# A change to a kernel

A Trainium2 kernel in Tile. Each change is traced through the code before it is run; then its result is given, and at the end why.

## The inputs

From the reference program:

~~~python
D_MODEL = 1024
BATCH = 1
SEQ = 512
DEPTH = 1
SB_HEADS = 8
SB_HEAD_DIM = 64
SB_WIDTH = SB_HEADS * SB_HEAD_DIM
Q_BLOCK = 128
RW_HEADS = 8
RW_HEAD_DIM = 64
RW_WIDTH = RW_HEADS * RW_HEAD_DIM
DECAY_LORA = 64
ICLR_LORA = 64
GATE_LORA = 128
GN_EPS = 64e-5
D_FF = 4 * D_MODEL
PLE_DIM = 256
NORM_EPS = 1e-6
SB_COLS = 3 * SB_WIDTH
RW_COLS = 3 * RW_WIDTH + DECAY_LORA + ICLR_LORA + GATE_LORA
GATE_COLS = 2 * D_MODEL
IN_COLS = SB_COLS + RW_COLS + GATE_COLS
kernel_name = "hybrid_stickbreak_rwkv7_gated_block"
_drawn_inputs = setup_inputs
def setup_inputs(seed: int = 0) -> dict:
    key = jax.random.key(seed)
    ks = jax.random.split(key, 26)
    nrm = lambda k, shape, fan_in: jax.random.normal(k, shape, jnp.float32) * (fan_in ** -0.5)
    gain = lambda k, shape: 1.0 + 0.02 * jax.random.normal(k, shape, jnp.float32)
    L = DEPTH
    return {
        "x": jax.random.normal(ks[0], (BATCH, SEQ, D_MODEL), jnp.float32),
        "p": jax.random.normal(ks[1], (DEPTH, BATCH, SEQ, PLE_DIM), jnp.float32),
        "attn_norm_g": gain(ks[2], (L, D_MODEL)),
        "w_in": nrm(ks[3], (L, D_MODEL, IN_COLS), D_MODEL),
        "shift_mu": jax.random.uniform(ks[4], (L, RW_COLS), jnp.float32, 0.0, 1.0),
        "decay_w0": jax.random.uniform(ks[5], (L, RW_WIDTH), jnp.float32, -3.0, 1.0),
        "decay_w2": 0.5 * nrm(ks[6], (L, DECAY_LORA, RW_WIDTH), DECAY_LORA),
        "iclr_a0": 0.1 * jax.random.normal(ks[7], (L, RW_WIDTH), jnp.float32),
        "iclr_a2": 0.5 * nrm(ks[8], (L, ICLR_LORA, RW_WIDTH), ICLR_LORA),
        "gate_g2": nrm(ks[9], (L, GATE_LORA, RW_WIDTH), GATE_LORA),
        "k_k": 0.85 + 0.02 * jax.random.normal(ks[10], (L, RW_WIDTH), jnp.float32),
        "k_a": gain(ks[11], (L, RW_WIDTH)),
        "r_k": 0.1 * jax.random.normal(ks[12], (L, RW_HEADS, RW_HEAD_DIM), jnp.float32),
        "ln_x_w": gain(ks[13], (L, RW_WIDTH)),
        "ln_x_b": 0.01 * jax.random.normal(ks[14], (L, RW_WIDTH), jnp.float32),
        "w_up_sb": nrm(ks[15], (L, SB_WIDTH, D_MODEL), SB_WIDTH),
        "w_up_rw": nrm(ks[16], (L, RW_WIDTH, D_MODEL), RW_WIDTH),
        "w_out": nrm(ks[17], (L, D_MODEL, D_MODEL), D_MODEL),
        "mlp_norm_g": gain(ks[18], (L, D_MODEL)),
        "w_ff1": nrm(ks[19], (L, D_MODEL, D_FF), D_MODEL),
        "w_ff2": nrm(ks[20], (L, D_FF, D_MODEL), D_FF),
        "ple_norm_g": gain(ks[21], (L, D_MODEL)),
        "w_ple_gate": nrm(ks[22], (L, D_MODEL, D_MODEL), D_MODEL),
        "w_ple_proj": nrm(ks[23], (L, PLE_DIM, D_MODEL), PLE_DIM),
        "final_norm_g": gain(ks[24], (D_MODEL,)),
    }
def setup_inputs(seed=0):
    import zlib
    import numpy as np
    out = dict(_drawn_inputs(seed))
    spreads = {}
    factors = {'attn_norm_g': 4.111,
     'decay_w2': 4.08,
     'iclr_a0': 4.384,
     'k_k': 200.0,
     'k_a': 8.0,
     'ln_x_w': 200.0,
     'ln_x_b': 200.0,
     'mlp_norm_g': 23.814,
     'ple_norm_g': 200.0,
     'final_norm_g': 23.02,
     'p': 16.207,
     'w_ple_gate': 34.358,
     'w_ple_proj': 16.116}
    for name, (base, spread) in spreads.items():
        noise = np.random.default_rng([zlib.crc32(name.encode()), seed]).standard_normal(out[name].shape)
        drawn = base * np.exp(spread * noise) if base else spread * noise
        out[name] = __import__('jax').numpy.asarray(drawn.astype(out[name].dtype))
    for name, factor in factors.items():
        out[name] = (out[name] * factor).astype(out[name].dtype)
    return out
~~~

## The kernel

This version passes the check below. Parts that the changes do not touch are left out, as marked.

~~~python
from contextlib import ExitStack, nullcontext
from itertools import cycle, islice
import numpy as np
import concourse.bass as bass
import concourse.tile as tile
from concourse import mybir
from concourse._compat import with_exitstack
F32 = mybir.dt.float32
F32R = mybir.dt.float32r
BF16 = mybir.dt.bfloat16
AF = mybir.ActivationFunctionType
ALU = mybir.AluOpType
PSUM = bass.MemoryType.PSUM
DRAM = bass.MemoryType.DRAM
P = 128
T = 512
D = 1024
KT = D // P
HP = 4
C = 64
NC = T // C
CP = NC // 2
DECAY = float(np.exp(-0.5))
NORM_EPS = 1e-6
GN_EPS = 64e-5
COLS = {}
_n = 0
for _name, _w in (("attn_g", 8), ("mlp_g", 8), ("ple_g", 8), ("final_g", 8), ("mu", 14), ("w0", 4), ("a0", 4),
                  ("k_k", 4), ("k_a", 4), ("r_k", 4), ("ln_w", 4), ("ln_b", 4)):
    COLS[_name] = _n
    _n += _w
NCOLS = _n
U_PLE, U_QKV, U_RW, U_GSB, U_GRW, U_UPSB, U_UPRW, U_OUT, U_FF1, U_FF2, U_GATE = range(11)
UNITS = {U_PLE: 2, U_QKV: 12, U_RW: 14, U_GSB: 8, U_GRW: 8, U_UPSB: 4, U_UPRW: 4, U_OUT: 8, U_FF1: 32, U_FF2: 32, U_GATE: 8}
U_S12, U_S3, U_S4 = range(11, 14)
UBASE = {}
_n = 0
for _u, _w in UNITS.items():
    UBASE[_u] = _n
    _n += _w
NUNITS = _n
SEVEN = {(1, 2), (2, 0), (2, 2), (3, 0), (3, 2)}
EARLY = (1, 3)
FF2_FROM = {0: 0, 1: 2, 3: 6, 5: 6, 6: 2}
K_ID, K_ONE, K_STRICT, K_INCL, K_B8, K_O8, K_S8, K_BO8, K_BO, K_TRI, K_NEG, K_CAUS = range(12)
def make_consts():
    i = np.arange(P)
    parts = {}
    parts[K_ID] = np.eye(P)
    blk = (i[:, None] // 64 == i[None, :] // 64).astype(np.float64)
    parts[K_BO] = blk
    parts[K_ONE] = np.full((P, P), 1.0 / D)
    parts[K_TRI] = -(i[:, None] >= i[None, :]).astype(np.float64)
    parts[K_NEG] = -np.ones((P, P))
    s, t = i[:, None] % C, np.arange(C)[None, :]
    parts[K_STRICT] = (s < t).astype(np.float64)
    parts[K_INCL] = (s <= t).astype(np.float64)
    j = np.arange(32)[None, :]
    parts[K_B8] = (i[:, None] % 32 // 8 == j // 8).astype(np.float64)
    parts[K_O8] = 1.0 - parts[K_B8]
    parts[K_S8] = (i[:, None] % 8 == np.arange(8)[None, :]).astype(np.float64)
    parts[K_BO8] = (i[:, None] // 8 == i[None, :] // 8).astype(np.float64)
    parts[K_CAUS] = np.where(i[:, None] >= i[None, :], -1e30, 0.0)
    off, n = {}, 0
    for k in sorted(parts):
        off[k] = n
        n += parts[k].shape[1]
    return np.ascontiguousarray(np.concatenate([parts[k] for k in sorted(parts)], 1).astype(np.float32)), off
CONSTS, COFF = make_consts()
NCONST = COFF[K_BO]
PADX = 504
PAD = 156
@with_exitstack
def tile_block(ctx: ExitStack, tc: tile.TileContext, xT, xt, pT, wts, lora, cols_d, gfin_d, consts_d, out, dbg=None):
    nc = tc.nc
    act, dve, pool, pe, sync = nc.scalar, nc.vector, nc.gpsimd, nc.tensor, nc.sync
    HALVES = (slice(0, 64), slice(64, 128))
    def r32(ap):
        return ap.bitcast(F32)
    const = ctx.enter_context(tc.tile_pool(name="const", bufs=1))
    wpool = ctx.enter_context(tc.tile_pool(name="wpool", bufs=3))
    dpool = ctx.enter_context(tc.tile_pool(name="dpool", bufs=1, space=DRAM))
    ple_d = dpool.tile([P, T // P, 512], F32, name="ple_d")
    o_sb = dpool.tile([P, HP, T], F32, name="o_sb")
    gates = dpool.tile([P, 2 * KT, T], F32, name="gates")
    upsb = dpool.tile([P, KT, T], F32, name="upsb")
    cst = const.tile([P, NCONST], F32, name="cst")
    cols = const.tile([P, NCOLS], F32, name="cols")
    bones = const.tile([P, P], F32R, name="bones")
    omm = const.tile([P, 14], F32, name="omm")
    const.tile([P, PAD], F32, name="pad")
    st2 = const.tile([P, 6, 4], F32, name="st2")
    lora_w = const.tile([P, 1024], F32, name="lora_w")
    w2a2, g2 = lora_w[:, 0:512], lora_w[:, 512:1024]
    def cc(k, w):
        return cst[:, COFF[k]:COFF[k] + w]
    ident, onesd = cc(K_ID, P), cc(K_ONE, P)
    def col(name, i):
        return cols[:, COLS[name] + i:COLS[name] + i + 1]
    LNEXP = "natural_log_exp_and_others"
    act.preload_act_table_set(LNEXP)
    seq = []
    for hp in range(HP):
        seq += [(U_QKV, hp), (U_QKV, 4 + hp), (U_QKV, 8 + hp)]
    seq += [(U_RW, 12), (U_RW, 13)]
    def mixes(hp):
        return [(U_RW, 4 + hp), (U_RW, hp), (U_RW, 8 + hp)]
    FILL = [mixes(1) + [(U_GSB, 0), (U_GSB, 1)], mixes(2) + [(U_GSB, 2), (U_GSB, 3)], mixes(3) + [(U_GSB, 4), (U_GSB, 5)],
            [(U_GSB, 6), (U_GSB, 7)] + [(U_GRW, m) for m in range(4)],
            [(U_GRW, m) for m in range(4, 8)] + [(U_UPSB, m) for m in range(4)]]
    seq += mixes(0) + sum(FILL, [])
    seq += [(U_UPRW, m) for m in range(4)]
    seq += [(U_OUT, m) for m in range(8)]
    seq += [(U_PLE, 0)]
    for qd in range(4):
        for kp in range(4):
            if (qd, kp) in SEVEN:
                seq += [(U_FF1, qd * 8 + kp), (U_S12, qd, kp), (U_S3, qd, kp), (U_S4, qd, kp)]
            else:
                seq += [(U_FF1, qd * 8 + kp), (U_FF1, qd * 8 + kp + 4)]
        seq += [(U_FF2, qd, i, p_) for i in range(7) for p_ in range(2)]
    seq += [(U_PLE, 1)]
    seq += [(U_GATE, m) for m in range(8)]
    ready, loaded, sums12 = {}, [], {}
    state = {"i": 0, "used": 0, "due": 0}
    AHEAD = 3
    homes = {}
    sources = {}
    changed = {}
    sP4 = {}
    def unit(i):
        if seq[i][0] == U_FF2:
            return wts[UBASE[U_FF2] + seq[i][1] * 8 + FF2_FROM[seq[i][2]] + seq[i][3]]
        if seq[i][0] == U_S12:
            return wts[UBASE[U_FF1] + seq[i][1] * 8 + seq[i][2] + 4]
        return wts[UBASE[seq[i][0]] + seq[i][1]]
    def load_to(n):
        while len(loaded) < min(n, len(seq)):
            i = len(loaded)
            loaded.append(None)
            if seq[i] not in sources and seq[i][0] not in (U_S3, U_S4):
                loaded[i] = wpool.tile([P, 1024], F32, name="w_raw", bufs=4)
                sync.dma_start(out=loaded[i], in_=unit(i))
    def four_sums(i):
        load_to(i + 1)
        a, b = loaded[i - 1], loaded[i]
        x = sums12[seq[i][1:]] = sP4["pool"].tile([P, 3, 512], F32, name="s124")
        dve.tensor_tensor(out=x[:, 0], in0=b[:, 0:512], in1=b[:, 512:1024], op=ALU.add)
        dve.tensor_tensor(out=x[:, 1], in0=x[:, 0], in1=a[:, 0:512], op=ALU.subtract)
        dve.tensor_tensor(out=b[:, 0:512], in0=a[:, 0:512], in1=b[:, 0:512], op=ALU.subtract)
        dve.tensor_tensor(out=x[:, 2], in0=a[:, 512:1024], in1=x[:, 1], op=ALU.subtract)
    def made(i):
        kind = seq[i][0]
        if seq[i] in sources:
            return sources[seq[i]]()
        if kind == U_S12:
            four_sums(i)
            return sums12[seq[i][1:]][:, 0:2].rearrange("p s x -> p (s x)")
        if kind == U_S3:
            return loaded[i - 1]
        if kind == U_S4:
            return sums12.pop(seq[i][1:])[:, 2]
        if seq[i] in changed:
            changed[seq[i]](loaded[i])
        return loaded[i]
    def fetch_to(n, ahead=0):
        while state["i"] < min(n, len(seq)):
            i = state["i"]
            state["i"] += 1
            load_to(i + 1 + ahead)
            raw = made(i)
            if seq[i] in homes:
                hi, lo = homes[seq[i]]()
            elif seq[i][0] == U_S4:
                hi = wpool.tile([P, 512], F32R, name="w_hi4", bufs=1)
                lo = wpool.tile([P, 512], F32R, name="w_lo4", bufs=1)
            else:
                hi = wpool.tile([P, 1024], F32R, name="w_hi")
                lo = wpool.tile([P, 1024], F32R, name="w_lo")
            with tc.issue_after(state["hx"]) if seq[i] == (U_FF1, 4) else nullcontext():
                state["cast"] = act.copy(out=hi, in_=raw).ins
            dve.tensor_tensor(out=lo, in0=raw, in1=r32(hi), op=ALU.subtract)
            ready.setdefault(seq[i], []).append((hi, lo))
    def weights(*u):
        assert seq[state["used"]] == u, (seq[state["used"]], u)
        state["used"] += 1
        fetch_to(state["used"])
        state["due"] = 3
        return ready[u].pop(0)
    def mm3(ps, w, base, rhs, k, first, last, t=slice(0, T), skip=False):
        hi, lo = w
        xh, xl = rhs
        wh, wl = hi[:, base + k * P:base + (k + 1) * P], lo[:, base + k * P:base + (k + 1) * P]
        pe.matmul(ps, wh, xh[:, k, t], start=first, stop=False, skip_group_check=skip)
        pe.matmul(ps, wh, xl[:, k, t], start=False, stop=False, skip_group_check=skip)
        pe.matmul(ps, wl, xh[:, k, t], start=False, stop=last, skip_group_check=skip)
        step()
    def step():
        state["due"] -= 1
        if state["due"] == 0:
            fetch_to(state["used"] + AHEAD - 1, 1)
    def rows3(ps, w, rhs, tt, k, first, last, cs=slice(0, 512)):
        xh, xl = (r[:, :, tt * P:(tt + 1) * P] for r in rhs)
        for j in range(2):
            wh, wl = (p_.rearrange("p (j f) -> p j f", j=2)[:, j, cs] for p_ in w)
            pe.matmul(ps, xh[:, k + j], wh, start=first and j == 0, stop=False, skip_group_check=True)
            pe.matmul(ps, xh[:, k + j], wl, start=False, stop=False, skip_group_check=True)
            pe.matmul(ps, xl[:, k + j], wh, start=False, stop=last and j == 1, skip_group_check=True)
            step()
    def product(ps, w, rhs, nk=KT, base=0, t=slice(0, T)):
        for k in range(nk):
            mm3(ps, w, base, rhs, k, k == 0, k == nk - 1, t)
    def product_steps(ps, w, rhs):
        for k in range(KT):
            mm3(ps, w, 0, rhs, k, k == 0, k == KT - 1)
            yield
    def split(hi, lo, src):
        act.copy(out=hi, in_=src)
        state["lo"] = dve.tensor_tensor(out=lo, in0=src, in1=r32(hi), op=ALU.subtract).ins
    def sum_squares(pool_, src, k, ssum):
        if k == 0:
            act.activation(out=ssum, in_=src, func=AF.Square)
            return
        sq = pool_.tile([P, T], F32, name="sq", bufs=2)[:, 0:src.shape[-1]]
        act.activation(out=sq, in_=src, func=AF.Square)
        if k == 1:
            dve.scalar_tensor_tensor(out=ssum, in0=sq, scalar=NORM_EPS * D / P, in1=ssum, op0=ALU.add, op1=ALU.add)
        else:
            dve.tensor_tensor(out=ssum, in0=ssum, in1=sq, op=ALU.add)
    def root(r, n, v):
        vi, ri = v.bitcast(mybir.dt.int32), r.bitcast(mybir.dt.int32)
        dve.tensor_scalar(out=ri, in0=vi, scalar1=1, scalar2=None, op0=ALU.logical_shift_right)
        dve.tensor_scalar(out=ri, in0=ri, scalar1=-1.0, scalar2=float(0x5f3759df), op0=ALU.mult, op1=ALU.add)
        for _ in range(3):
            dve.tensor_tensor(out=n, in0=r, in1=r, op=ALU.mult)
            dve.scalar_tensor_tensor(out=n, in0=n, scalar=-0.5, in1=v, op0=ALU.mult, op1=ALU.mult)
            dve.scalar_tensor_tensor(out=r, in0=n, scalar=1.5, in1=r, op0=ALU.add, op1=ALU.mult)
    def newton(r, n, vh, eng):
        eng.tensor_scalar(out=n, in0=r, scalar1=r, scalar2=vh, op0=ALU.mult, op1=ALU.mult)
        return eng.tensor_scalar(out=r, in0=n, scalar1=1.5, scalar2=r, op0=ALU.add, op1=ALU.mult)
    def rsqrt(r, nt, src):
        act.activation(out=r, in_=src, func=AF.Ln)
        act.activation(out=r, in_=r, func=AF.Exp, scale=-0.5)
        square = act.activation(out=nt, in_=r, func=AF.Square)
        dve.scalar_tensor_tensor(out=nt, in0=nt, scalar=-0.5, in1=src, op0=ALU.mult, op1=ALU.mult)
        dve.scalar_tensor_tensor(out=r, in0=nt, scalar=1.5, in1=r, op0=ALU.add, op1=ALU.mult)
        return square
    def rstd_of(pool_, ps, ssum, r=None):
        n = ssum.shape[-1]
        pe.matmul(ps, onesd, ssum, start=True, stop=True)
        if r is None:
            r = pool_.tile([P, T], F32, name="rstd", bufs=2)[:, 0:n]
        nt = pool_.tile([P, T], F32, name="nt", bufs=1)[:, 0:n]
        state["square"] = rsqrt(r, nt, ps)
        return r
    pr = ctx.enter_context(tc.tile_pool(name="pr", bufs=1, side="right"))
    o_rw = pr.tile([P, HP, T], F32, name="o_rw")
    orw = []
    sP = ctx.enter_context(ExitStack())
    pa = sP.enter_context(tc.tile_pool(name="pa", bufs=1))
    psm = ctx.enter_context(tc.tile_pool(name="psm", bufs=2, space=PSUM))
    with ExitStack() as sA:
        h_hi = pa.tile([P, KT, T], F32R, name="h_hi")
        h_lo = pa.tile([P, KT, T], F32R, name="h_lo")
        h = (h_hi, h_lo)
        rs = pa.tile([P, T], F32, name="rs")
        def drive(*parts):
            parts = [list(p_) for p_ in parts]
            todo = [[n, g_, 0] for n, g_ in parts if n]
            while todo:
                t = min(todo, key=lambda x: (x[2] + 0.5) / x[0])
                t[2] += 1
                if next(t[1], "end") == "end":
                    todo.remove(t)
        t12 = pa.tile([P, T], F32, name="t12")
        t13 = pa.tile([P, T], F32, name="t13")
        def mixed(i, dst):
            w = weights(U_RW, i)
            ps = psm.tile([P, T], F32, name="ps_m")
            yield from product_steps(ps, w, h)
            u = pa.tile([P, T], F32, name="u", tag="gg", bufs=2)
            dve.tensor_tensor(out=u, in0=ps, in1=rs, op=ALU.mult)
            act.activation(out=dst, in_=u, func=AF.Copy, scale=omm[:, i:i + 1])
            dve.scalar_tensor_tensor(out=dst[:, 1:T], in0=u[:, 0:T - 1], scalar=col("mu", i),
                                     in1=dst[:, 1:T], op0=ALU.mult, op1=ALU.add)
        mix = {}
        def mixed_unit(i):
            mix[i] = pa.tile([P, T], F32, name="mix", bufs=4)
            yield from mixed(i, mix[i])
        def early_mixes():
            yield from mixed(12, t12)
            yield from mixed(13, t13)
            for u in mixes(0):
                yield from mixed_unit(u[1])
        with ExitStack() as s1:
            p1 = s1.enter_context(tc.tile_pool(name="p1", bufs=2))
            ps1 = s1.enter_context(tc.tile_pool(name="ps1", bufs=2, space=PSUM))
            def ps_z():
                return ps1.tile([P, T], F32, name="ps_z", bufs=5)
            ZB = [0, 512, 1024, 896]
            ZN = [512, 384, 256, 128]
            BANKS = [(0, 512), (512, 512), (1024, 256)]
            warm = p1.tile([P, T], BF16, name="warm", tag="sp")
# ... lines 304 to 308 left out
            ssum = p1.tile([P, T], F32, name="ssum", tag="wl")
            raws = [wpool.tile([P, 1024], F32, name="w_raw", bufs=4) for _ in range(2)]
            first_w = [[wpool.tile([P, 1024], F32R, name=n) for n in ("w_hi", "w_lo")] for _ in range(2)]
            xs_in = {}
            def first_weights(i, part):
                cs = slice(part * 512, part * 512 + 512)
                sync.dma_start(out=raws[i][:, cs], in_=unit(i)[:, cs])
                split(first_w[i][0][:, cs], first_w[i][1][:, cs], raws[i][:, cs])
            def first_x(k):
                x_in = p1.tile([P, 2, T], F32, name="x_in", tag=("sp", "sph", "spl", "wh")[k // 2]) if k % 2 == 0 else xs_in[k - 1][0]
                sync.dma_start(out=x_in[:, k % 2, :], in_=xT[:, k, :])
                xs_in[k] = x_in, x_in[:, k % 2, :]
                act.activation(out=h_hi[:, k, :], in_=xs_in[k][1], func=AF.Copy, scale=col("attn_g", k))
                dve.scalar_tensor_tensor(out=h_lo[:, k, :], in0=xs_in[k][1], scalar=col("attn_g", k), in1=r32(h_hi[:, k, :]),
                                         op0=ALU.mult, op1=ALU.subtract)
# ... lines 324 to 340 left out
            first = p1.tile([P, 4 * P], F32, name="first", tag="sums", bufs=1)
            sync.dma_start(out=first, in_=consts_d[:, NCONST:NCONST + 4 * P])
            tri, neg = (p1.tile([P, P], F32R, name=n, bufs=1) for n in ("tri", "neg"))
            ident_b, caus_b = (p1.tile([P, P], BF16, name=n, bufs=1) for n in ("ident_b", "caus_b"))
            def c1(k):
                return first[:, COFF[k] - NCONST:COFF[k] - NCONST + P]
            heads, late = {}, []
            qls = [[p1.tile([P, T], F32R, name=f"ql{n}{hh}", bufs=1) for hh in range(2)] for n in range(2)]
# ... lines 349 to 351 left out
            def projected(hp, i, ps):
                if i == 0:
                    t = p1.tile([P, T], F32, name="qT", tag="qkv", bufs=3)
                    dve.scalar_tensor_tensor(out=t, in0=ps, scalar=0.125, in1=rs, op0=ALU.mult, op1=ALU.mult)
                    qq = [p1.tile([P, T], F32R, name=f"qq{hh}") for hh in range(2)]
# ... lines 357 to 362 left out
                elif i == 1:
                    t = p1.tile([P, T], F32, name="kT", tag="qkv", bufs=3)
                    dve.tensor_tensor(out=t, in0=ps, in1=rs, op=ALU.mult)
                    kk = [p1.tile([P, T], F32R, name=f"kk{hh}") for hh in range(2)]
# ... lines 367 to 370 left out
                else:
                    t = p1.tile([P, T], F32, name="vT", tag="qkv", bufs=3)
                    dve.tensor_tensor(out=t, in0=ps, in1=rs, op=ALU.mult)
                    late.append([3, hp, t])
            def token_major(hp, t):
                ps = psm.tile([P, T], F32, name="ps_m")
                for j in range(4):
                    pe.transpose(out=ps[:, j * P:(j + 1) * P], in_=t[:, j * P:(j + 1) * P], identity=ident)
                vv = p1.tile([P, 4, 2, 2, 64], F32R, name="vv")
                ps4 = ps.rearrange("p (j h d) -> p j h d", j=4, h=2)
                act.copy(out=vv[:, :, :, 0, :], in_=ps4)
                dve.tensor_tensor(out=vv[:, :, :, 1, :], in0=ps4, in1=r32(vv[:, :, :, 0, :]), op=ALU.subtract)
                heads[hp] += [vv, p1.tile([P, T], F32, name="oo", bufs=1)]
            def projections(hp, which=range(3)):
                for i in which:
                    w = weights(U_QKV, i * 4 + hp)
                    ps = psm.tile([P, T], F32, name="ps_m") if (hp, i) > (1, 0) else ps_z()
                    yield from product_steps(ps, w, h)
                    projected(hp, i, ps)
            BLOCKS = ((2, (2,)), (1, (1, 3)), (0, (0,)))
            def z(zt, j, lo=0, n=None):
                b = 0 if j == 0 else (2 if j == 2 else 1)
                s = ZB[j] - BANKS[b][0] + lo
                n = ZN[j] - lo if n is None else n
                return zt[b][:, s:s + n]
            def scores(hp, hh, got):
                qq, ql, kk = heads[hp][:3]
                sp = p1.tile([P, 1280], F32, name="sp")
                sph = p1.tile([P, 1280], F32R, name="sph")
                spl = p1.tile([P, 1280], F32R, name="spl")
                zt = {}
                got.update(zt=zt, sp=sp, sph=sph, spl=spl)
                for b, js in BLOCKS:
# ... lines 404 to 416 left out
                    if b == 1:
                        sums = p1.tile([P, 512], F32, name="sums", bufs=1)
                        hi, lo = (p1.tile([P, 640], F32R, name=name) for name in ("sums_hi", "sums_lo"))
# ... lines 420 to 430 left out
            def attend(hp, hh, got):
# ... lines 432 to 434 left out
                wh = p1.tile([P, 1280], F32R, name="wh")
                wl = p1.tile([P, 1280], F32R, name="wl")
                ps_o = ps1.tile([P, T], F32, name="ps_o", bufs=1)
                def output(js):
                    for j in js:
                        for part in (wh, wl):
                            pe.matmul(ps_o[:, j * P:T], vv[:, j, hh, :, :].rearrange("p a d -> p (a d)"),
                                      part[:, ZB[j]:ZB[j] + ZN[j]], start=j == 2 and part is wh, stop=j == 0 and part is wl,
                                      skip_group_check=True)
# ... lines 444 to 467 left out
            pss = [psm.tile([P, T], F32, name="ps_m") for _ in range(2)]
# ... lines 469 to 487 left out
            def early():
                for hp in range(1, HP):
                    yield from projections(hp)
                yield from early_mixes()
            def with_late(steps):
                for _ in steps:
                    for l in late[:]:
                        l[0] -= 1
                        if l[0] < 0:
                            late.remove(l)
                            token_major(*l[1:])
                    yield
# ... lines 500 to 502 left out
            NSTEP = 11
# ... lines 504 to 511 left out
        with ExitStack() as s2:
            p2 = s2.enter_context(tc.tile_pool(name="p2", bufs=1))
            ps2 = s2.enter_context(tc.tile_pool(name="ps2", bufs=4, space=PSUM))
            keep = p2.tile([P, T], F32, name="keep", tag="tmp", bufs=5)
# ... lines 516 to 522 left out
            Sb = [p2.tile([P, P], F32, name=f"S{i}") for i in range(6)]
# ... lines 524 to 526 left out
            Z = p2.tile([P, 8, P], F32, name="Z")
            pool.memset(Z, 0.0)
            NBIG, NMID = 9, 3
            def ps_gen():
                return ps2.tile([P, T], F32, name="ps_g", bufs=3)
            lw, lx = (p2.tile([P, 2, T], F32R, name=n, tag="big", bufs=NBIG) for n in ("lw", "lx"))
            lxl = [p2.tile([P, T], F32R, name=f"lxl{i}", tag="tmp", bufs=5) for i in range(2)]
# ... lines 534 to 541 left out
            for hp in range(HP):
                csl = slice(hp * P, (hp + 1) * P)
                for i, (name, got) in enumerate((("w0", cum_), ("a0", a_all))):
# ... lines 545 to 547 left out
                    t = p2.tile([P, T], F32, name=name, bufs=HP)
# ... lines 549 to 553 left out
            def ps_chain():
                return ps2.tile([P, T], F32, name="ps_c", bufs=2)
            def tmp(dt=F32):
                return p2.tile([P, T], dt, name="tmp", bufs=5)
            def head_sums(src):
                sh, sl_ = tmp(F32R), tmp(F32R)
                act.copy(out=sh, in_=src)
                dve.tensor_tensor(out=sl_, in0=src, in1=r32(sh), op=ALU.subtract)
                yield
                ps = ps_gen()
                pe.matmul(ps, bones, sh, start=True, stop=False)
                pe.matmul(ps, bones, sl_, start=False, stop=True)
                return ps
            osb, done = [], []
            def fill(u, i):
# ... lines 569 to 572 left out
                if u == U_UPSB:
                    if not osb:
                        for j in range(2):
                            t = [p2.tile([P, 2, T], F32R, name="osb", tag="big", bufs=NBIG) for _ in range(2)]
# ... lines 577 to 593 left out
                ps = psm.tile([P, T], F32, name="ps_m")
                yield from product_steps(ps, w, h)
                gg = pa.tile([P, T], F32, name="gg", bufs=2)
                dve.tensor_tensor(out=gg, in0=ps, in1=rs, op=ALU.mult)
                sync.dma_start(out=gates[:, i + (KT if u == U_GRW else 0), :], in_=gg)
                if (u, i) == (U_GRW, 7):
                    both = pa.tile([P, 2, HP, T], F32R, name="orw", tag="h_hi")
# ... lines 601 to 603 left out
            def prepare(hp, got):
# ... lines 605 to 607 left out
                gx = p2.tile([P, NC, C + 1], F32, name="gx")
# ... lines 609 to 611 left out
                gc_ = p2.tile([P, NC], F32, name="gc_", bufs=2)
# ... lines 613 to 629 left out
                Q = p2.tile([P, CP, 6, C], F32, name="Q", bufs=2)
                BK = p2.tile([P, NC, 2, C], F32, name="BK", tag="big", bufs=NBIG)
                BK4 = BK.rearrange("p (cp q) s t -> p cp (q s) t", q=2)
                def ct(x):
                    return x.rearrange("p (cp q t) -> p cp q t", cp=CP, q=2)
# ... lines 635 to 652 left out
                bon = p2.tile([P, T], F32, name="bon", bufs=2)
                dve.tensor_tensor(out=bon, in0=ps, in1=v_, op=ALU.mult)
                BKt = p2.tile([P, NC, P], F32, name="BKt", tag="big", bufs=NBIG)
# ... lines 656 to 662 left out
                Vt = p2.tile([P, CP, P], F32, name="Vt", tag="mid", bufs=NMID)
# ... lines 664 to 667 left out
                UV = p2.tile([P, CP, 2, P], F32, name="UV", tag="big", bufs=NBIG)
# ... lines 669 to 671 left out
                MA = p2.tile([P, 8, P], F32, name="MA", tag="big", bufs=NBIG)
# ... lines 673 to 677 left out
                LM = p2.tile([P, 8, 2, C], F32, name="LM", tag="big", bufs=NBIG)
                DE = p2.tile([P, 2, NC, C], F32, name="DE", tag="big", bufs=NBIG)
# ... lines 680 to 701 left out
                LX = p2.tile([P, 8, 2, 32], F32, name="LX")
                X, N = LX[:, :, 0, :], LX[:, :, 1, :]
                own8 = p2.tile([P, 8, 32], F32, name="own8")
                X8 = p2.tile([P, 2, 8, 8], F32, name="X8")
                b8, o8 = (cc(k, 32).rearrange("p (o t) -> p o t", o=1) for k in (K_B8, K_O8))
                s8 = cc(K_S8, 8)
                QUADS = [slice(r * 32, r * 32 + 32) for r in range(4)]
                def times(left, slots):
                    rhs = LX[:, :, slots, :]
                    n = rhs.shape[2]
                    ps = ps_gen()[:, 0:8 * n * 32].rearrange("p (k s x) -> p k s x", k=8, s=n)
                    for k in range(8):
                        for rows in QUADS:
                            last = pe.matmul(ps[rows, k], left[rows, k, :], rhs[rows, k], start=True, stop=True)
                    got.setdefault("inverse", last)
                    return ps
                def transposed(src):
                    t = p2.tile([P, 8, 32], F32, name="LB", bufs=2)
                    dve.transpose(out=t, in_=src)
                    return t
# ... lines 722 to 735 left out
                tc.add_manual_dep(product_.ins, beside.ins.name,
# ... lines 737 to 751 left out
                LB = transposed(N)
                yield
                ps = times(LB, slice(0, 2))
                LB = transposed(ps[:, :, 1])
# ... lines 756 to 789 left out
                UV0 = p2.tile([P, CP, 2, C], F32, name="UV0", tag="mid", bufs=NMID)
                W = p2.tile([P, CP, 2, C], F32, name="W", tag="mid", bufs=NMID)
# ... lines 792 to 806 left out
            def scan(hp, got, following):
                csl = slice(hp * P, (hp + 1) * P)
                Q, DE, UV, UV0, BKt, gc_, bon = (got[n] for n in ("Q", "DE", "UV", "UV0", "BKt", "gc_", "bon"))
                y = p2.tile([P, CP, P], F32, name="y", tag="gn", bufs=2)
                S = None
                psy = [ps_chain() for _ in range(2)]
                for c in range(NC):
# ... lines 814 to 824 left out
                    if c < NC - 1:
                        gc = gc_[:, c:c + 1]
                        ps = ps2.tile([P, T], F32, name="ps_s", bufs=1)
# ... lines 828 to 832 left out
                        else:
                            Sg = p2.tile([P, C], F32, name="Sg", bufs=4)
# ... lines 835 to 838 left out
                        S = Sn
# ... lines 840 to 851 left out
                st = p2.tile([P, 4, 8], F32, name="st", bufs=2)
                def each(i):
                    return st[:, i, :].rearrange("p (j o) -> p j o", o=1).broadcast_to([P, 8, C])
                dve.tensor_reduce(out=st[:, 0, :], in_=y3, axis=mybir.AxisListType.X, op=ALU.add)
                dve.scalar_tensor_tensor(out=y3, in0=each(0), scalar=-1.0 / C, in1=y3, op0=ALU.mult, op1=ALU.add)
                sq = p2.tile([P, CP, P], F32, name="sq2", tag="gn", bufs=2)
# ... lines 858 to 866 left out
                yf = p2.tile([P, T], F32, name="yf", tag="gn", bufs=2)
# ... lines 868 to 875 left out
            def filling(units):
                for u in units:
                    yield from fill(*u)
# ... lines 879 to 886 left out
    px = ctx.enter_context(tc.tile_pool(name="px", bufs=1, side="right"))
    TT = T // P
    xs = px.tile([P, TT, D], F32, name="xs")
    hx = [px.tile([P, KT, T], F32R, name=f"hx{i}") for i in range(2)]
    px.tile([P, PADX], F32, name="padx")
    pins = pr.tile([P, 2, 2, T], F32R, name="pins", tag="o_rw")
    pin = [pins[:, i] for i in range(2)]
    COLHALF = (slice(0, 512), slice(512, D))
    ps4 = ctx.enter_context(tc.tile_pool(name="ps4", bufs=6, space=PSUM))
    banks = cycle((psm, psm) + (ps4,) * 6)
    def ps_main():
        return next(banks).tile([P, T], F32, name="ps_m")
    def by_token(u, i, rhs, half):
        pss = [ps_main() for _ in range(TT)]
        for kk in range(4):
            w = weights(u, i + half * 4 + kk)
            for tt in range(TT):
                rows3(pss[tt], w, rhs, tt, kk * 2, kk == 0, kk == 3)
        return pss
# ... lines 906 to 919 left out
    def embeddings(tts, w, dst):
        for tt in tts:
            ps = ps_main()
            rows3(ps, w, pin, tt, 0, True, True)
            act.copy(out=dst(tt), in_=ps)
    def norm_of(pool_, name):
        st = pool_.tile([P, 3, TT], F32, name=name)
        sq = pool_.tile([P, D], F32, name="sqj", tag="T2a")
        for tt in range(TT):
            act.activation(out=sq, in_=xs[:, tt, :], func=AF.Square, accum_out=st[:, 0, tt:tt + 1])
        dve.tensor_scalar(out=st[:, 0, :], in0=st[:, 0, :], scalar1=1.0 / D, scalar2=NORM_EPS, op0=ALU.mult, op1=ALU.add)
        root(st[:, 1, :], st[:, 2, :], st[:, 0, :])
        return st[:, 1, :]
    with ExitStack() as s3:
        p3 = s3.enter_context(tc.tile_pool(name="p3", bufs=1))
        mg = [pa.tile([P, KT, T], F32R, name="mg0", tag="h_lo"), p3.tile([P, KT, T], F32R, name="mg1")]
        for tt in range(TT):
            sync.dma_start(out=xs[:, tt, :], in_=xt[:, tt, :])
        praw = p3.tile([P, 2, T], F32, name="praw")
        sync.dma_start(out=praw, in_=pT)
        for m in range(8):
            early = {0: ("mix", "mix"), 1: ("mix", "mix"), 2: ("gg", "gg")}.get(m)
            ga, gb = (pa.tile([P, T], F32, name=n, tag=early[j], bufs=4 if early[j] == "mix" else 2) if early else
                      p3.tile([P, T], F32, name=n, bufs=3) for j, n in enumerate(("ga", "gb")))
# ... lines 944 to 958 left out
        wo = [[p3.tile([P, 1024], F32R, name=f"wo{kk}{i}") for i in range(2)] for kk in range(3)]
        for kk in range(3):
            homes[(U_OUT, 4 + kk)] = lambda kk=kk: wo[kk]
        xsc = pa.tile([P, TT, D], F32, name="xsc", tag="h_hi")
        def taken(ps, tt, half):
            xb = xs[:, tt, COLHALF[half]]
            dve.tensor_tensor(out=xb, in0=ps, in1=xb, op=ALU.add)
            sq = p3.tile([P, T], F32, name="sqx", bufs=2)
            act.activation(out=sq, in_=xb, func=AF.Square, accum_out=st2[:, half, tt:tt + 1])
            if half == 0:
                a, ah = st2[:, 0, tt:tt + 1], st2[:, 2, tt:tt + 1]
                dve.tensor_scalar(out=a, in0=a, scalar1=1.0 / D, scalar2=NORM_EPS, op0=ALU.mult, op1=ALU.add)
                dve.tensor_scalar(out=ah, in0=a, scalar1=-0.5, scalar2=None, op0=ALU.mult)
        def scaled(tt):
            a, b, ah, vh, r, n = (st2[:, i, tt:tt + 1] for i in range(6))
            with tc.issue_after(state["load"].ins):
                act.activation(out=r, in_=b, func=AF.Ln, scale=1.0 / D, bias=a)
            act.activation(out=r, in_=r, func=AF.Exp, scale=-0.5)
            dve.tensor_scalar(out=vh, in0=b, scalar1=-0.5 / D, scalar2=ah, op0=ALU.mult, op1=ALU.add)
            newton(r, n, vh, dve)
            state["scaled"] = act.activation(out=xsc[:, tt], in_=xs[:, tt], func=AF.Copy, scale=r).ins
# ... lines 980 to 997 left out
        def set_aside(tt, t):
            act.copy(out=t, in_=pss[tt])
            sync.dma_start(out=ple_d[:, tt, :], in_=t)
        set_aside(0, pa.tile([P, T], F32, name="pl", tag="mix", bufs=4))
# ... lines 1002 to 1004 left out
    p4 = sM.enter_context(tc.tile_pool(name="p4", bufs=1))
    HT = T // 2
    sP4["pool"] = p4
    pt = sM.enter_context(tc.tile_pool(name="pt", bufs=1, side="right"))
    tb = [pt.tile([P, 4, 4, HT], F32R, name=f"tb{i}") for i in range(2)]
    fA2 = [p4.tile([P, 4, 2, HT], F32R, name=f"fA2{i}") for i in range(2)]
    fS = [p4.tile([P, 4, 4, HT], F32R, name=f"fS{i}") for i in range(2)]
    def part(two, j):
        return [t[:, :, j] for t in two]
    fA11s = pr.tile([P, 2, 4, HT], F32R, name="fA11", tag="o_rw")
    fA11 = [fA11s[:, i] for i in range(2)]
    LEFT = (fA11, part(fA2, 0), part(fS, 1), part(fS, 0), part(fS, 3), part(fS, 2), part(fA2, 1))
    def minus(out, a, b):
        dve.tensor_tensor(out=out, in0=a, in1=b, op=ALU.subtract)
    def plus(out, a, b):
        dve.tensor_tensor(out=out, in0=a, in1=b, op=ALU.add)
    pair = {}
    def rows_of():
        return p4.tile([P, 4, HT], F32, name="r", bufs=2)
    def operands(kp, r, a11=True):
        a, b, c, d = (r[:, i] for i in range(4))
        sums = const.tile([P, 4, HT], F32, name="sums", tag="lora_w")
        if a11:
            split(fA11[0][:, kp], fA11[1][:, kp], c)
        split(fA2[0][:, kp], fA2[1][:, kp], r[:, 0:2])
        minus(sums[:, 3], c, d)
        plus(sums[:, 0], d, b)
        minus(sums[:, 1], sums[:, 0], c)
        minus(sums[:, 2], a, sums[:, 1])
        split(fS[0][:, kp], fS[1][:, kp], sums)
        state["anchor"] = state["lo"]
    def squared(ps, kp, upper):
        if not upper:
            pair["r"] = rows_of()
        r = pair["r"]
        own = r[:, 0:2] if upper else r[:, 2:4]
        own = own.rearrange("p j t -> p (j t)")
        act.activation(out=own, in_=ps, func=AF.Relu)
        act.activation(out=own, in_=own, func=AF.Square)
        if not upper and kp == 3:
            split(fA11[0][:, kp], fA11[1][:, kp], r[:, 2])
        if upper:
            operands(kp, r, kp < 3)
    def right_sums():
        def b(i, k, t):
            return r32(hx[i][:, k * 4:k * 4 + 4, t * HT:t * HT + HT])
        def parts(n):
            act.copy(out=tb[0][:, n], in_=t)
            yield
            dve.tensor_tensor(out=tb[1][:, n], in0=t, in1=r32(tb[0][:, n]), op=ALU.subtract)
        def difference(k, t, k2, t2):
            minus(x, b(0, k, t), b(0, k2, t2))
            plus(x, x, b(1, k, t))
            minus(x, x, b(1, k2, t2))
        t = p4.tile([P, 3, 512], F32, name="tsum", tag="s124").rearrange("p s x -> p (s x)")[:, 0:1024]
# ... lines 1060 to 1070 left out
    def block_product(ps, w, base, rhs, first):
        for k in range(4):
            mm3(ps, w, base, rhs, k, first and k == 0, k == 3, slice(0, HT), True)
    TA, TB = slice(0, HT), slice(HT, T)
    def seven(qd, kp):
        def right(k, t):
            return [h[:, k * 4:k * 4 + 4, t] for h in hx]
        def sums_(n):
            return [t[:, n] for t in tb]
        r = rows_of()
        X, Y, W, Z = (ps_main()[:, 0:HT] for _ in range(4))
# ... lines 1082 to 1103 left out
    def early_sums(qd, p_):
        def block(n, i, where):
            sync.dma_start(out=where, in_=wts[UBASE[U_FF2] + qd * 8 + i + p_])
            return where
        b11 = blocks["T2", p_] = p4.tile([P, 1024], F32, name=f"B11{'ab'[p_]}")
        b12 = blocks["T3", p_] = p4.tile([P, 1024], F32, name=f"B12{'ab'[p_]}")
        block("B12", 4, b12)
        b22 = block("B22", 6, wpool.tile([P, 1024], F32, name="w_raw", bufs=4))
        block("B11", 0, b11)
        minus(b12, b22, b12)
        plus(b11, b12, b11)
# ... lines 1115 to 1120 left out
    def seventh(qd, i, pss):
        op = LEFT[i]
        first, last = pss is None, True
        pss = pss or [ps_main() for _ in range(2)]
        for p_ in range(2):
            w = weights(U_FF2, qd, i, p_)
            for t2 in range(2):
                rows3(pss[t2], w, op, t2, p_ * 2, first and p_ == 0, p_ == 1)
        return pss
    def to_x(pss, th, half):
        for t2 in range(2):
            xb = xs[:, th * 2 + t2, COLHALF[half]]
            state["anchor"] = dve.tensor_tensor(out=xb, in0=pss[t2], in1=xb, op=ALU.add).ins
    right = right_sums()
    MORE = ((0, 0), (0, 2), (0, 4), (0, 6), (1, 0))
    def more(*where):
        if where in MORE:
            with tc.issue_after(state["anchor"]):
                next(right, None)
    for qd in range(4):
        for kp in range(4):
            if kp in EARLY:
                early_sums(qd, EARLY.index(kp))
            if (qd, kp) in SEVEN:
                seven(qd, kp)
            else:
                for m in (kp, kp + 4):
# ... lines 1148 to 1150 left out
                    if qd == 0 and m == 0:
                        with tc.issue_after(state["cast"]):
                            pls = [p4.tile([P, 2, T], F32, name="pl", tag="r", bufs=2) for _ in range(2)]
# ... lines 1154 to 1157 left out
        V = seventh(qd, 0, None)
        to_x(V, 0, 0)
        to_x(seventh(qd, 1, None), 0, 0)
        V = seventh(qd, 2, V)
        to_x(V, 0, 1)
        more(qd, 4)
        W = seventh(qd, 3, None)
        to_x(W, 1, 1)
        V = seventh(qd, 4, V)
        to_x(V, 1, 1)
        more(qd, 5)
        W = seventh(qd, 5, W)
        to_x(W, 0, 1)
        more(qd, 6)
        V = seventh(qd, 6, V)
        to_x(V, 1, 0)
    pins = pr.tile([P, 2, 2, T], F32R, name="pins2", tag="o_rw")
    praw = p4.tile([P, 2, T], F32, name="praw2", tag="r", bufs=2)
# ... lines 1176 to 1179 left out
    p4 = ctx.enter_context(tc.tile_pool(name="p5", bufs=1))
    wg = [p4.tile([P, 4, 1024], F32R, name=f"wg{i}") for i in range(2)]
    for kk in range(4):
        homes[(U_GATE, 4 + kk)] = lambda kk=kk: [t[:, kk, :] for t in wg]
    ple = p4.tile([P, TT, D], F32, name="ple")
    sync.dma_start(out=ple[:, :, COLHALF[0]], in_=ple_d)
    gfin = p4.tile([P, D], F32, name="gfin")
# ... lines 1187 to 1192 left out
    s4 = p4.tile([P, TT, 4], F32, name="s4")
    r4 = p4.tile([P, 4, TT], F32, name="r4")
    def gated(ps, tt, cs, i, own=False, behind=None):
        n = ps.shape[-1]
        t = p4.tile([P, T], F32, name="t4", bufs=3)[:, 0:n]
# ... lines 1198 to 1201 left out
        sq = p4.tile([P, T], F32, name="sq4", bufs=2)[:, 0:n]
# ... lines 1203 to 1209 left out
    fin = [p4.tile([P, D], F32, name="fin", bufs=TT) for _ in range(TT)]
    def with_gain(tt, cs):
        dve.tensor_tensor(out=fin[tt][:, cs], in0=xs[:, tt, cs], in1=gfin[:, cs], op=ALU.mult)
    def mean(tt, eng):
        v, vh = r4[:, 0, tt:tt + 1], r4[:, 3, tt:tt + 1]
        a, b = s4[:, tt, 0:1], s4[:, tt, 1:2]
        eng.tensor_scalar(out=v, in0=b, scalar1=a, scalar2=1.0 / D, op0=ALU.add, op1=ALU.mult)
        eng.tensor_scalar(out=vh, in0=b, scalar1=a, scalar2=-0.5 / D, op0=ALU.add, op1=ALU.mult)
        return v, vh
    def root_of(tt, v, vh, eng):
        r, n = (r4[:, i, tt:tt + 1] for i in (1, 2))
        vi, ri = v.bitcast(mybir.dt.int32), r.bitcast(mybir.dt.int32)
        dve.tensor_scalar(out=ri, in0=vi, scalar1=1, scalar2=None, op0=ALU.logical_shift_right)
        dve.tensor_scalar(out=ri, in0=ri, scalar1=-1.0, scalar2=float(0x5f3759df), op0=ALU.mult, op1=ALU.add)
        for _ in range(3):
            last = newton(r, n, vh, eng)
        return r, last.ins
    def first_scaled(tt, r, n):
        last = act.activation(out=fin[tt][:, 0:n], in_=fin[tt][:, 0:n], func=AF.Copy, scale=r)
        sync.dma_start(out=out[:, tt, 0:n], in_=fin[tt][:, 0:n])
        return last.ins
    def others_scaled(tt, r, n):
        dve.tensor_scalar(out=fin[tt][:, n:D], in0=fin[tt][:, n:D], scalar1=r, scalar2=None, op0=ALU.mult)
        sync.dma_start(out=out[:, tt, n:D], in_=fin[tt][:, n:D])
# ... lines 1234 to 1239 left out
    def rest(tt, cs):
        ps = ps_main()
        for kk in range(4):
            rows3(ps[:, cs], ws[kk], hx, tt, kk * 2, kk == 0, kk == 3, cs)
        return ps[:, cs], tt, slice(512 + cs.start, 512 + cs.stop)
    before = None
# ... lines 1246 to 1254 left out
        before = tt, r, 512
# ... lines 1256 to 1278 left out
    def feat(x):
        return np.ascontiguousarray(x.T.reshape(-1, P, T).transpose(1, 0, 2))
    def units(w):
        k, m = w.shape
        return w.reshape(k // P, P, m // P, P).transpose(2, 1, 0, 3).reshape(m // P, P, k)
    def grouped(w):
        u = units(w)
        n = 1024 // u.shape[2]
        return u.reshape(-1, n, P, u.shape[2]).transpose(0, 2, 1, 3).reshape(-1, P, 1024)
    def rows(w):
        k, m = w.shape
        return w.reshape(k // 256, 2, P, m // 512, 512).transpose(3, 0, 2, 1, 4).reshape(-1, P, 1024)
# ... lines 1291 to 1316 left out
def kernel(**inputs):
    import concourse.bacc as bacc
    from concourse.bass_utils import run_bass_kernel_spmd
    arrays = layout(inputs)
    nc = bacc.Bacc("TRN2", target_bir_lowering=False, num_devices=1, dynamic_dma_scratch_size=2048)
    args = [nc.dram_tensor(n, v.shape, mybir.dt.from_np(v.dtype), kind="ExternalInput").ap() for n, v in arrays.items()]
    args.append(nc.dram_tensor("out_0_dram", (P, T // P, D), F32, kind="ExternalOutput").ap())
    with tile.TileContext(nc) as tc:
        tile_block(tc, *args)
    r = run_bass_kernel_spmd(nc, [arrays], core_ids=[0])
    got = r.results[0]["out_0_dram"]
    return np.ascontiguousarray(got.transpose(1, 0, 2)).reshape(1, T, D)
~~~

## The check

Each version is built for the chip and then run in the instruction-level simulator with its race detector on. The run must end, and the outputs must be finite and agree with the reference within bounds. A version can fail by a data race, a semaphore race, a deadlock, NaN or inf, wrong values, a read of memory that it has not written, or a refusal by the build. The simulator fills memory that was never written with NaN and refuses most reads of bytes that still belong to an earlier tile. Tile gives a tile its slot at its first write; tiles of one tag take their slots in the order in which the code first writes them, while other ready work may be reordered; a deadlock over slots is found when the kernel is built. The race detector takes semaphore waits and drains, with what follows from them, as order. Queue order serves between TensorE's matmuls and transposes, except in the row-tile case below; on another engine it does not order a compute instruction's write after an earlier compute instruction's read, whatever the distance. It also counts as data races, when nothing orders them, two engines on one PSUM bank and 32-partition quadrant, reads included; two matmuls from different row tiles of one tiling mode into one bank and quadrant; and two Pool instructions in which different Q7 cores both read or both write the same 16 partitions, the cores being counted from each operand's start partition. A wait on an engine's compute instruction covers its earlier compute instructions. Most reads of SBUF or PSUM bytes last written under another tensor's name are refused, padding included.

## Change 1, to the kernel above

~~~diff
--- before.py
+++ after.py
@@ -39,7 +39,7 @@
     UBASE[_u] = _n
     _n += _w
 NUNITS = _n
-SEVEN = {(1, 2), (2, 0), (2, 2), (3, 0), (3, 2)}
+SEVEN = {(1, 2), (2, 0), (2, 2), (3, 0), (3, 2), (0, 1)}
 EARLY = (1, 3)
 FF2_FROM = {0: 0, 1: 2, 3: 6, 5: 6, 6: 2}
 K_ID, K_ONE, K_STRICT, K_INCL, K_B8, K_O8, K_S8, K_BO8, K_BO, K_TRI, K_NEG, K_CAUS = range(12)
~~~

### Trace

1. The diff has one hunk: `SEVEN` gains `(0, 1)`. In `seq`, quarter 0, kp=1 changes from `(U_FF1,1),(U_FF1,5)` to `(U_FF1,1),(U_S12,0,1),(U_S3,0,1),(U_S4,0,1)`. In the main loop kp=1 of qd 0 calls `seven(0, 1)` in place of the two-unit branch. Touched: tags `w_raw`, `w_hi`/`w_lo`, `w_hi4`/`w_lo4`, `s124`, `r`, the operands `tb`, and PSUM tiles from `ps_main`. No new semaphore is written by hand.

2. Order of units. Does `weights` still match `seq`? Both sides test `(qd, kp) in SEVEN`, so they change together. `unit` maps S12 to `UBASE[U_FF1] + 0*8 + 1 + 4`, which is unit 5, the one formerly named `(U_FF1,5)`. S3 and S4 load nothing. Index and shape [P,1024] agree.

3. The `s124` slot. It has one buffer, shared by `x` of `four_sums` and by `t` of `right_sums` (`name="tsum", tag="s124"`). With `(U_FF1,4)` at index j, `weights` sets used=j+1 and the third step calls `fetch_to(j+3, 1)`, which makes index j+2, the S12. So `x` is first written while the product of unit 4 is being traced.

4. When does `t` come? A generator body runs only at its first `next`, under `more`, which needs `state["anchor"]`. Among the printed lines `operands` sets that, when `upper` is true, after unit 4's product; the first `more` call of the loop is in omitted lines, as are lines 1060 to 1070. By that order `x` precedes `t`. Is there a slot cycle? `x` is freed after the S12 and S4 casts; S4 has its own `w_hi4`/`w_lo4`, and S12 takes the `w_hi` slot of unit 0, whose product comes earlier. None of those needs `t`, so no cycle follows from the printed lines.

5. `w_raw`, four slots. kp=1 is in `EARLY`, so `early_sums(0, 0)` also takes a `w_raw` for `b22`. At that point units 4, 1 and S12's raw are the neighbours; `b22` is read by `minus(b12, b22, b12)` and `plus` follows without it, so it frees soon. Unit 4's raw is already consumed by its cast. This closes.

6. The right operands. `seven` defines `right(k, t)` from `hx` and `sums_(n)` as `[t[:, n] for t in tb]`. Who writes `tb`? Only `parts(n)` in `right_sums`: `act.copy(out=tb[0][:, n], in_=t)`, then `yield`, then `dve.tensor_tensor(out=tb[1][:, n], ...)`. `right = right_sums()` is made once and advanced only where `where in MORE`: `(0,0), (0,2), (0,4), (0,6), (1,0)`.

7. Hand run of that generator. Four n exist in `tb` (`[P, 4, 4, HT]`). The step at (0,0) runs to the first `yield`: by the printed pattern a high part of one n is written, and `tb[1]` not at all if that yield is the one in `parts`. The following steps at (0,2), (0,4), (0,6) go on to later n, and (1,0) is the fifth and last. The old first member of `SEVEN` in loop order was (1,2), after all five.

8. The new trip. `seven(0, 1)` is traced after (0,0) and before (0,2). Could the missing parts be written earlier by something else? `tb` tiles are allocated in `pt` with no other write printed, and `more(qd, 4)` and `more(qd, 6)` are after the `for kp` loop. A later write in the code cannot be a producer for an earlier read; Tile makes it wait as a write after a read. Moreover the (0,2) step sits behind the anchor of its own place.

9. Consequence. The matmuls of `seven(0, 1)` that take `sums_(n)` as moving operand read slices of `tb[0]` and all of `tb[1]` that nothing has written. Where a slice has memory, it holds NaN fill or older bytes of another tile in the right-hand pool space. The calls of `sums_` lie in omitted lines 1082 to 1103, but that function exists solely to supply `tb` to these products.

10. Remaining places. `w_hi4` has one buffer and one user per seven; `rows_of` rotates two buffers as in other trips; `ps_main` halves stay within one bank each. Nothing there precedes step 9.

11. Forecast: the read of unwritten `tb` is certain on every schedule, since it is fixed by program order. A builder stall over the slotless `tb[1]` is a lesser possibility. The expected first failure is a read of never-written memory.

Verdict before the run: it reads memory that it has not written, or goes out of bounds (chance of passing: 3 in 100).

### Result

The version read memory that it had not written, or went out of bounds.

~~~text
RuntimeError: Attempt to read data for sbuf tensor tb0_5124 (id: 590) accessed memory that's potentially conflicting with
  - wo00_4708 (line 959, id: 556)
~~~

## Trying a fix

Steps 6 to 9 found it: `tb0_5124` (id 590) is the first `tb` tile, whose unwritten bytes still belong to `wo00_4708` (line 959, id 556). The repair must trace the rest of `right` before the first `seven`; draining there keeps the new member.

~~~diff
--- before.py
+++ after.py
@@ -1143,4 +1143,6 @@
                 early_sums(qd, EARLY.index(kp))
             if (qd, kp) in SEVEN:
+                for _ in right:
+                    pass
                 seven(qd, kp)
             else:
~~~

Draining `right` writes every part of both `tb` tiles before `seven(0, 1)` reads them; later `next(right, None)` calls do nothing. No tile is added. The risk is the single `s124` slot: `tsum` may wait for the S4 cast of `x`, traced later. That cast needs only `x`, `w_hi4` and `w_lo4`, so it can be scheduled ahead and no cycle appears. Left-out lines of `seven` and the generator remain a smaller doubt. Chance of passing: 77 in 100.

The patched version passed the check.

The run confirms that draining `right` before the first `seven` cures the read; it was not run on a chip. The spread of the generator's steps over the places in `MORE` is given up, and later `more` calls find it exhausted. "That cast needs only `x`, `w_hi4` and `w_lo4`" is wrong: the cast reads `x` and writes `w_hi4`; the subtract, which reads `x` too, writes `w_lo4`, and `tsum` waits for both. That no cycle arises, and that draining writes every part of both `tb` tiles, leaned on left-out lines.

## Why change 1 failed

The deciding rule is the check's: most reads of bytes last written under another tensor's name are refused. Before the change `(1, 2)` was the earliest member of `SEVEN`, after all five entries of `MORE` in quarter order, so each `sums_(n)` met finished sums.

A chip would be harmed too, likely: the matmuls would multiply stale SBUF bytes as `tb`, and nothing in the code writes them first. Not run on a chip.

The trace in hindsight. The forecast was right. Steps 6 to 8 decided it. The message settles step 9's doubt between NaN fill and "older bytes of another tile" in favour of the latter.

Step 9's "all of `tb[1]`" rested on step 7's conditional reading of the left-out yields, and the message names only the first `tb` tile. Steps 4, 5, 7, 8 and 9 lean on left-out lines of `right_sums`, `seven` and the main loop. Step 11's builder stall over a slotless `tb[1]` did not come first.

Step 5 says "Unit 4's raw is already consumed by its cast"; the cast is followed by `dve.tensor_tensor(out=lo, in0=raw, ...)`, which reads it too. Step 4's "freed after the S12 and S4 casts" leaves out the same second reader.

To carry over. When a change to a schedule set makes a branch run earlier, find every writer of the operands that the branch reads, and check that the staged step that writes each part it reads stands before the new first trip in program order.
